# A change to a kernel

A Trainium2 kernel in raw Bass. Each change is traced through the code before it is run; then its result is given, and at the end why.

## The inputs

From the reference program:

~~~python
D_MODEL = 1024
BATCH = 1
SEQ = 256
DEPTH = 2
DEC_BATCH = 1
DEC_SEQ = 64
PAST_LEN = 512
CHUNK = 64
N_HEADS = 8
HEAD_DIM = 64
D_ATTN = N_HEADS * HEAD_DIM
IDX_HEADS = 8
IDX_DIM = 64
TOPK_MAX = 256
D_CONF = 512
CONF_WIDTH = 31
D_SC = 512
SC_WIDTH = 3
N_BRANCH = 3
D_BRANCH = 512
D_FF = 2816
N_EXPERTS = 8
TOP_K_EXPERTS = 2
D_FF_EXPERT = 1408
N_DENSE = (DEPTH + 1) // 2
N_MOE = DEPTH // 2
EPS = 1e-6
SPLIT_SIZES = (D_ATTN, HEAD_DIM, HEAD_DIM, IDX_HEADS * IDX_DIM, IDX_DIM, IDX_HEADS,
               2 * D_CONF, 3 * D_SC, N_BRANCH * D_MODEL)
D_IN = D_ATTN + 2 * HEAD_DIM + IDX_HEADS * IDX_DIM + IDX_DIM + IDX_HEADS + 2 * D_CONF + 3 * D_SC + N_BRANCH * D_MODEL
kernel_name = "streaming_hybrid_dsa_conformer_shortconv"
~~~

The reference program's inputs, by name, type and shape:

~~~text
x_prompt: float32 [1, 256, 1024]
x_sample: float32 [1, 64, 1024]
cache_k: float32 [2, 1, 512, 64]
cache_v: float32 [2, 1, 512, 64]
cache_idx_k: float32 [2, 1, 512, 64]
state_conv_conformer: float32 [2, 1, 30, 512]
state_conv_short: float32 [2, 1, 2, 512]
c_prompt: float32 [1, 1024]
c_sample: float32 [1, 1024]
w_ada: float32 [2, 1024, 6144]
b_ada: float32 [2, 6144]
g_norm_mix: float32 [2, 1024]
g_norm_ffn: float32 [2, 1024]
w_in: float32 [2, 1024, 6856]
w_dw_conf: float32 [2, 31, 512]
b_dw_conf: float32 [2, 512]
ln_conf_g: float32 [2, 512]
ln_conf_b: float32 [2, 512]
w_dw_short: float32 [2, 3, 512]
w_branch: float32 [2, 3, 512, 1024]
w_out: float32 [2, 1024, 1024]
w_ffn_in: float32 [1, 1024, 5632]
w_ffn_out: float32 [1, 2816, 1024]
w_router: float32 [1, 1024, 8]
b_router: float32 [1, 8]
w_exp_in: float32 [1, 8, 1024, 2816]
w_exp_out: float32 [1, 8, 1408, 1024]
g_final: float32 [1024]
~~~

## The kernel

This version passes the check below. Parts that the changes do not touch are left out, as marked.

~~~python
from contextlib import ExitStack
import numpy as np
import concourse.bass as bass
from concourse import mybir
F32 = mybir.dt.float32
U32 = mybir.dt.uint32
I32 = mybir.dt.int32
ALU = mybir.AluOpType
ACT = mybir.ActivationFunctionType
AX = mybir.AxisListType.X
P = 128
D = 1024
DC = D // P
TP, TS = 256, 64
T = TP + TS
TW = T + TS
DEPTH = 2
# ... lines 18 to 20 left out
NH, HD = 8, 64
# ... lines 22 to 27 left out
DFF, DFE, NE = 2816, 1408, 8
FC, EC = DFF // P, DFE // P
# ... lines 30 to 41 left out
TAKEN = float(np.float32(-3e38))
# ... lines 43 to 45 left out
UC_P, UC_S = CH, 2 * CH + TP
US_P, US_S = SH, 2 * SH + TP
R_BADA, R_GMIX, R_GFFN, R_BDW, R_LNG, R_LNB, R_WSH, R_GFIN, R_C = 0, 48, 56, 64, 68, 72, 76, 88, 96
# ... lines 49 to 54 stand in the diff
    stages = [("ada", 0, 24, 0), ("ada", 1, 24, 0)]
    for l in range(DEPTH):
        stages += [("qkv", l, 7, 0), ("glu", l, 4, 1), ("cxs", l, 4, 1), ("bgate", l, 2, 0), ("gates", l, 12, 0),
                   ("short", l, 4, 1), ("attn", l, 4, 1), ("conf", l, 4, 1), ("out", l, 4, 1)]
# ... lines 59 to 65 stand in the diff
        t += count * uses_tmp
    return first, tmp
def build(nc, x_prompt, x_sample, cache_k, cache_v, cache_idx_k, state_conv_conformer, state_conv_short,
# ... lines 69 to 72 left out
    first, tmp_before = plan()
    ADA_CHUNKS = 2 * 24
    with ExitStack() as ctx:
        def sb(name, shape, dt=F32):
            return ctx.enter_context(nc.sbuf_tensor(name, shape, dt))
        def sem(name):
            return ctx.enter_context(nc.semaphore(name))
        xT = sb("xT", [P, DC, T])
        hT = sb("hT", [P, DC, T])
        tok = sb("tok", [P, 3 * D])
# ... lines 83 to 103 left out
        tmp = sb("tmp", [P, 2, 2, T])
# ... lines 105 to 108 left out
        vec = sb("vec", [P, DEPTH, NROWS])
        dwc = sb("dwc", [P, DEPTH, CW * BC])
        cT = sb("cT", [P, DC, 2])
        mods = sb("mods", [P, DEPTH, 48, 2])
        gain = sb("gain", [P, DEPTH, 2, DC, 2])
        hist = sb("hist", [P, DEPTH, BC, CH + SH])
        ident = sb("ident", [P, P])
        ones = sb("ones", [P, P])
        top8 = sb("top8", [P, 8])
        iws = sb("iws", [P, 3, NH])
        nmax = sb("nmax", [P, 2])
        psums = sb("psums", [P, 2])
# ... lines 121 to 128 stand in the diff
        comb = sb("comb", [P, 3, NE])
        comb2 = sb("comb2", [P, NE])
        rsc = sb("rsc", [P, 8])
# ... lines 132 to 142 stand in the diff
        confT = qT
        shortT = u_short[:, :, :].rearrange("p a b -> p (a b)")[:, 0:BC * T].rearrange("p (a b) -> p a b", a=BC)
        rel = merged[:, :, :].rearrange("p a b -> p (a b)")[:, 0:1920].rearrange("p (a b) -> p a b", a=2)
        sq = merged
        acc = merged
        mmp = ctx.enter_context(nc.psum_tensor("mmp", [P, 4, 512], F32))
        lg = ctx.enter_context(nc.psum_tensor("lg", [P, 1024], F32))
        px = ctx.enter_context(nc.psum_tensor("px", [P, 512], F32))
        py = ctx.enter_context(nc.psum_tensor("py", [P, 512], F32))
        consts_ready = sem("consts_ready")
        w_full = [sem(f"w_full{i}") for i in range(SLOTS)]
        chunk_done = sem("chunk_done")
        pair_evac = sem("pair_evac")
        tmp_ready = sem("tmp_ready")
        tmp_free = sem("tmp_free")
# ... lines 158 to 161 left out
        pro_tr = sem("pro_tr")
        pro_copied = sem("pro_copied")
        c_ready = sem("c_ready")
        mods_ready = sem("mods_ready")
# ... lines 166 to 201 left out
        hid_ready = sem("hid_ready")
        rt_done = sem("rt_done")
# ... lines 204 to 211 stand in the diff
        y_stored = sem("y_stored")
        dve_step = sem("dve_step")
        pool_step = sem("pool_step")
        w3 = {"in": w_in.rearrange("l (c p) n -> l p c n", p=P),
              "ada": w_ada.rearrange("l (c p) n -> l p c n", p=P),
# ... lines 217 to 222 left out
        def slot_view(slot, k, n):
            return ring[:, slot, 0:k * n].rearrange("p (k n) -> p k n", k=k)
# ... lines 225 to 228 left out
        def _(sp):
            def load(n, parts, it=None, per=SLOTS):
                if it is not None:
                    sp.wait_ge(chunk_done, it * per + (n - SLOTS + 1))
                elif n >= SLOTS:
                    sp.wait_ge(chunk_done, n - SLOTS + 1)
                assert len(parts) == 2
                for dst, src in parts:
                    sp.dma_start(dst, src).then_inc(w_full[n % SLOTS], 16)
            def halves(v, src, k):
                return [(v[:, 0:k // 2], src[:, 0:k // 2]), (v[:, k // 2:k], src[:, k // 2:k])]
            def cols(n, src, c0, k=DC, width=2 * P):
                return halves(slot_view(n % SLOTS, k, width), src[:, :, c0:c0 + width], k)
            def two_blocks(n, src, ca, cb, k=DC):
                v = slot_view(n % SLOTS, k, 2 * P)
                return [(v[:, :, 0:P], src[:, :, ca:ca + P]), (v[:, :, P:2 * P], src[:, :, cb:cb + P])]
# ... lines 245 to 258 left out
            for l in range(DEPTH):
# ... lines 260 to 290 left out
                if l % 2 == 0:
                    n0 = first["ffn_in", l]
                    with sp.Fori(0, FC // SLOTS) as it:
                        for k in range(SLOTS):
                            load(n0 + k, dyn_two(n0 + k, w3["ffn_in"][l // 2], it * (SLOTS * P) + P * k, DFF), it)
                    for k in range(FC - FC % SLOTS, FC):
                        load(n0 + k, two_blocks(n0 + k, w3["ffn_in"][l // 2], P * k, DFF + P * k))
                    n0 = first["ffn_out", l]
                    with sp.Fori(0, DC // SLOTS) as it:
                        for k in range(SLOTS):
# ... lines 301 to 321 stand in the diff
            for l in range(DEPTH):
                pool.wait_ge(pro_copied, 14)
# ... lines 324 to 329 left out
                for stage, buf, op, os in (("glu", u_conf, UC_P, UC_S), ("cxs", u_short, US_P, US_S)):
                    for j in range(BC):
                        t = tmp_before[stage, l] + j
                        pool.wait_ge(tmp_ready, t + 1)
# ... lines 334 to 337 left out
                        nc.gpsimd.sem_inc(tmp_free, 1)
        @block.tensor
        def _(pe):
            def group(out, pairs, **kw):
                for i, (a, b) in enumerate(pairs):
                    ins = nc.tensor.matmul(out, a, b, start=(i == 0), stop=(i == len(pairs) - 1), **kw)
                return ins
            def w_wait(n, it=None):
                if it is None:
                    pe.wait_ge(w_full[n % SLOTS], 32 * (n // SLOTS + 1))
                else:
                    pe.wait_ge(w_full[n % SLOTS], it * 32 + 32 * (n // SLOTS + 1))
# ... lines 350 to 355 left out
            def pair_chunk(n, rhs, k=DC, blocks=((0, P), (P, P)), it=None, each=None, width=2 * P):
# ... lines 357 to 365 left out
                ins.then_inc(chunk_done, 1)
            def norm_sums(k):
                pe.wait_ge(sq_ready, k + 1)
                group(py[:, 0:T], [(ones[:], sq[:, c, :]) for c in range(DC)]).then_inc(sum_ready, 1)
            def h_rhs(i):
                return hT[:, i, :]
            def h_each(k):
                return lambda i: pe.wait_ge(h_ready, DC * k + i + 1)
            batch = [0]
            def pro(trs):
                b = batch[0]
                batch[0] += 1
                if b >= 4:
                    pe.wait_ge(pro_copied, b - 3)
# ... lines 380 to 386 stand in the diff
                               (b[:, P:P + CW * BC], vrows[0:CW * BC, l, 1, :], CW * BC)])
            pe.wait_ge(x_loaded, 32)
            for t in range(3):
                m = P if t < 2 else TS
                for g in range(2):
                    pro(lambda b: [(b[:, j * P:j * P + m], x_tok[0:m, t, (4 * g + j) * P:(4 * g + j + 1) * P], m)
                                   for j in range(4)])
            pe.wait_ge(caches_loaded, 16 * 14)
            for l in range(DEPTH):
                for m in range(2):
                    pro(lambda b: [(b[:, j * P:(j + 1) * P], craw[:, l, m, j, :], P) for j in range(4)])
# ... lines 398 to 415 stand in the diff
                pair_chunk(n, h_rhs, blocks=((0, P),), width=P, each=h_each(2 * l))
                pair_chunk(n + 1, h_rhs, blocks=((0, P),), width=P)
# ... lines 418 to 421 left out
                pe.wait_ge(pair_evac, n + 3 - ADA_CHUNKS + 1)
                for t in range(3):
                    bank = (lg[:, 0:512], lg[:, 512:1024], px)[t]
# ... lines 425 to 449 left out
                for s, (buf, c0, w) in enumerate(((u_conf, UC_P + TP - CH, CH), (u_conf, UC_S + TS - CH, CH),
                                                  (u_short, US_P + TP - SH, SH), (u_short, US_S + TS - SH, SH))):
                    bank = (lg[:, 0:512], lg[:, 512:1024], px, py)[s]
# ... lines 453 to 536 left out
                if l % 2 == 0:
# ... lines 538 to 543 left out
                    n0 = first["ffn_in", l]
# ... lines 545 to 549 left out
                    pe.wait_ge(hid_ready, FC)
# ... lines 551 to 553 left out
                else:
                    for c in range(DC):
                        pe.wait_ge(h_ready, DC * (2 * l + 1) + c + 1)
                    pe.wait_ge(router_loaded, 32)
                    for t in range(3):
                        m = P if t < 2 else TS
                        ts = slice(t * P, t * P + m)
# ... lines 561 to 593 stand in the diff
                t, g = b // 2, b % 2
                m = P if t < 2 else TS
                if b >= 4:
                    pe.wait_ge(y_copied, b - 3)
                for j in range(4):
                    ins = nc.tensor.transpose(mmp[0:m, b % 4, j * P:(j + 1) * P], hT[:, 4 * g + j, t * P:t * P + m],
                                              ident[:])
                ins.then_inc(y_tr, 1)
        @block.scalar
        def _(act):
            copy = nc.scalar.copy
# ... lines 605 to 615 left out
            act.dma_start(x_tok[:, 0:2, :], x_prompt[0].rearrange("(t p) d -> p t d", p=P)).then_inc(x_loaded, 16)
            act.dma_start(x_tok[0:TS, 2, :], x_sample[0]).then_inc(x_loaded, 16)
            for l in range(DEPTH):
                for m, cache in enumerate((cache_k, cache_idx_k)):
                    src = cache[l, 0].rearrange("(k p) d -> p k d", p=P)
                    for r in range(2):
                        act.dma_start(craw[:, l, m, :, r * HD:(r + 1) * HD], src).then_inc(caches_loaded, 16)
# ... lines 623 to 625 left out
            act.dma_start(wr[:], w_router[0].rearrange("(c p) e -> p c e", p=P)).then_inc(router_loaded, 16)
            act.dma_start(br[:], b_router[0:1, :]).then_inc(router_loaded, 16)
            act.wait_ge(pro_copied, 1)
# ... lines 629 to 634 stand in the diff
                act.wait_ge(ms_ready, k + 1)
                nc.scalar.activation(std[:], var[:], ACT.Sqrt).then_inc(std_ready, 1)
                for c in range(DC):
                    act.wait_ge(xn_ready, DC * k + c + 1)
                    for s, ts in enumerate((slice(0, TP), slice(TP, T))):
                        b = shift_of(c, s)
                        ins = nc.scalar.activation(hT[:, c, ts], hT[:, c, ts], ACT.Identity, scale=gain_of(c, s),
                                                   bias=0.0 if b is None else b)
                    ins.then_inc(h_ready, 1)
            def chunk_wait(n, it=None, per=SLOTS):
                act.wait_ge(chunk_done, n + 1 if it is None else it * per + (n + 1))
            def pair(n, b, m=P):
                return mmp[0:m, 2 * (n % 2) + b, 0:T]
            def to_tmp(n, t, f0, f1, it=None):
                chunk_wait(n, it)
                if it is not None:
                    act.wait_ge(tmp_free, it * SLOTS + (t - 1))
                elif t >= 2:
                    act.wait_ge(tmp_free, t - 1)
                ins = nc.scalar.activation(tmp[:, t % 2, 0, :], pair(n, 0), f0)
                if f1 is not None:
                    ins = nc.scalar.activation(tmp[:, t % 2, 1, :], pair(n, 1), f1)
                ins.then_inc(tmp_ready, 1)
                act.wait_ge(tmp_ready, (t + 1) if it is None else it * SLOTS + (t + 1))
                act.sem_inc(pair_evac, 1)
            for l in range(DEPTH):
                def gain_of(which):
                    return lambda c, s: gain[:, l, which, c, s:s + 1]
# ... lines 663 to 669 stand in the diff
                copy(kT[:, 0:T], pair(n, 0))
                copy(kT[:, T:TW], pair(n, 0)[:, TP:T])
                copy(kTs[:, l, PAST:NKS], pair(n, 0)[:, TP:T]).then_inc(pair_evac, 1)
                n += 1
                chunk_wait(n)
                copy(ikT[:, 0:T], pair(n, 0))
                copy(ikT[:, T:TW], pair(n, 0)[:, TP:T])
                copy(ikTs[:, l, PAST:NKS], pair(n, 0)[:, TP:T]).then_inc(pair_evac, 1)
                for j in range(2):
# ... lines 679 to 682 left out
                    ins.then_inc(pair_evac, 1)
# ... lines 684 to 688 left out
                for t in range(3):
                    act.wait_ge(kv_tr, 3 * l + t + 1)
                    bank = (lg[:, 0:512], lg[:, 512:1024], px)[t]
# ... lines 692 to 785 left out
                for c in range(BC):
                    ins = nc.scalar.activation(confT[:, c, :], hT[:, c, :], ACT.Silu,
                                               scale=vec[:, l, R_LNG + c:R_LNG + c + 1],
                                               bias=vec[:, l, R_LNB + c:R_LNB + c + 1])
# ... lines 790 to 794 left out
                if l % 2 == 0:
                    n0, t0 = first["ffn_in", l], tmp_before["ffn_in", l]
# ... lines 797 to 799 left out
                    for k in range(FC - FC % SLOTS, FC):
                        to_tmp(n0 + k, t0 + k, ACT.Silu, ACT.Copy)
                    n0, t0 = first["ffn_out", l], tmp_before["ffn_out", l]
                    with act.Fori(0, DC // SLOTS) as it:
                        for k in range(SLOTS):
                            to_tmp(n0 + k, t0 + k, ACT.Copy, None, it)
                else:
# ... lines 807 to 827 stand in the diff
                if t < 2:
                    act.dma_start(y_prompt[0, t * P:(t + 1) * P, :], x_tok[:, t, :]).then_inc(y_stored, 16)
                else:
                    act.dma_start(y_sample[0], x_tok[0:TS, t, :]).then_inc(y_stored, 16)
            act.wait_ge(y_stored, 48)
            act.wait_ge(stored, 16 * 10 * DEPTH)
        @block.vector
        def _(dve):
            V = nc.vector
            steps = [0]
            def link(ins):
                steps[0] += 1
                ins.then_inc(dve_step, 1)
                dve.wait_ge(dve_step, steps[0])
            b = 0
            def pro(dst, src):
                nonlocal b
                dve.wait_ge(pro_tr, b + 1)
                if not isinstance(dst, list):
                    dst, src = [dst], [src]
                for i, (d, s) in enumerate(zip(dst, src)):
                    ins = V.tensor_copy(d, s(mmp[:, b % 4, :]))
                ins.then_inc(pro_copied, 1)
                b += 1
            for l in range(DEPTH):
                dve.wait_ge(pro_tr, b + 1)
                link(V.tensor_copy(vec[:, l, :], mmp[:, b % 4, 0:NROWS]))
                V.tensor_copy(dwc[:, l, :], mmp[:, b % 4, P:P + CW * BC]).then_inc(pro_copied, 1)
                b += 1
            for t in range(3):
                m = P if t < 2 else TS
# ... lines 859 to 861 left out
            for l in range(DEPTH):
                for dst in (kTs, ikTs):
# ... lines 864 to 879 stand in the diff
                V.tensor_scalar(var[:], py[:, 0:T], 1.0 / D, EPS, ALU.mult, ALU.add).then_inc(ms_ready, 1)
                dve.wait_ge(std_ready, k + 1)
                link(V.reciprocal(rstd[:], std[:]))
                for c in range(DC):
                    V.tensor_tensor(hT[:, c, :], xT[:, c, :], rstd[:], ALU.mult).then_inc(xn_ready, 1)
# ... lines 885 to 887 left out
            for l in range(DEPTH):
# ... lines 889 to 904 left out
                for a, z, k in score_areas:
                    for r in range(k // 8):
                        src = score if r == 0 else work
# ... lines 908 to 1017 left out
                if l % 2 == 0:
                    t0 = tmp_before["ffn_in", l]
                    def gate_up(t, f, wait_to):
                        dve.wait_ge(tmp_ready, wait_to)
                        V.tensor_tensor(f, tmp[:, t % 2, 0, :], tmp[:, t % 2, 1, :], ALU.mult).then_inc(hid_ready, 1)
                    with dve.Fori(0, FC // SLOTS) as it:
                        for k in range(SLOTS):
                            f = hid[:, bass.ds(it * SLOTS + k, 1), :].rearrange("p a t -> p (a t)")
                            gate_up(t0 + k, f, it * SLOTS + (t0 + k + 1))
                            dve.wait_ge(hid_ready, it * SLOTS + (k + 1))
                            dve.sem_inc(tmp_free, 1)
                    for k in range(FC - FC % SLOTS, FC):
                        gate_up(t0 + k, hid[:, k, :], t0 + k + 1)
                        dve.wait_ge(hid_ready, k + 1)
                        dve.sem_inc(tmp_free, 1)
                    t0 = tmp_before["ffn_out", l]
                    for k in range(DC):
                        dve.wait_ge(tmp_ready, t0 + k + 1)
                        add_to_x(k, tmp[:, (t0 + k) % 2, 0, :], 1).then_inc(tmp_free, 1)
# ... lines 1037 to 1045 stand in the diff
                        link(V.max(out=top8[0:m, :], in_=rl[0:m, t, :]))
                        link(V.max_index(out=idx_u[0:m, :], in_max=top8[0:m, :], in_values=rl[0:m, t, :]))
# ... lines 1048 to 1085 stand in the diff
                dve.sem_inc(x_ready, 1)
            norm(4)
            for b in range(6):
                t, g = b // 2, b % 2
                m = P if t < 2 else TS
                dve.wait_ge(y_tr, b + 1)
                V.tensor_copy(x_tok[0:m, t, g * 512:(g + 1) * 512], mmp[0:m, b % 4, :]).then_inc(y_copied, 1)
# ... lines 1093 to 1115 left out
~~~

## The check

Each version is built for the chip and then run in the instruction-level simulator with its race detector on. The run must end, and the outputs must be finite and agree with the reference within bounds. A version can fail by a data race, a semaphore race, a deadlock, NaN or inf, wrong values, a read of memory that it has not written, or a refusal by the build. The simulator fills memory that was never written with NaN and refuses most reads of bytes that still belong to an earlier tile.

## Change 1, to the kernel above

~~~diff
--- before.py
+++ after.py
@@ -49,6 +49,9 @@
 NROWS = 112
 SLOTS = 4
 SLOT = 2 * EC * P
+NP = (2 * T - NE) // P + NE
+CPP = 18
+GW = (512, 512, DFE - 1024)
 NUNITS = 12
 def plan():
     first, tmp, n, t = {}, {}, 0, 0
@@ -59,7 +62,7 @@
         if l % 2 == 0:
             stages += [("ffn_in", l, FC, 1), ("ffn_out", l, DC, 1)]
         else:
-            stages += [("moe", l, 16, 1)]
+            stages += [("moe", l, CPP, 0)]
     for name, l, count, uses_tmp in stages:
         first[name, l], tmp[name, l] = n, t
         n += count
@@ -121,8 +124,11 @@
         prec = sb("prec", [P, 2])
         wr = sb("wr", [P, DC, NE])
         br = sb("br", [1, NE])
-        iota_i = sb("iota_i", [P, NE], I32)
-        iota_f = sb("iota_f", [P, NE])
+        iota_i = sb("iota_i", [P, P], I32)
+        iota_f = sb("iota_f", [P, P])
+        upper = sb("upper", [P, P])
+        pass_i = sb("pass_i", [P, NP + 2], I32)
+        wslot = sb("wslot", [P, 1])
         idx_u = sb("idx_u", [P, 8], U32)
         idx_f = sb("idx_f", [P, 8])
         rl = sb("rl", [P, 3, NE])
@@ -132,11 +138,30 @@
         x_tok = tok[:, :].rearrange("p (t d) -> p t d", t=3)
         st_out = tok[:, 0:4 * DB].rearrange("p (s d) -> p s d", s=4)
         kvtok = tok[:, 4 * DB:4 * DB + 3 * 328].rearrange("p (t d) -> p t d", t=3)
-        comb_bc = tok[:, 0:NE * T].rearrange("p (e t) -> p e t", e=NE)
+        h_tok = x_tok
         wide_flat = wide[:, :, :].rearrange("p a b -> p (a b)")
         vrows = wide_flat[:, 0:DEPTH * 256].rearrange("p (l m c) -> p l m c", l=DEPTH, m=2)
+        modrow = wide_flat[:, 4608:4608 + DEPTH * 1536].rearrange("p (l n) -> p l n", l=DEPTH)
         craw = wide_flat[:, 512:512 + DEPTH * 1024].rearrange("p (l m k c) -> p l m k c", l=DEPTH, m=2, k=4)
         hraw = wide_flat[:, 2560:2560 + DEPTH * 1024].rearrange("p (l m c) -> p l m c", l=DEPTH, m=2)
+        xg = wide_flat[:, 0:1024].rearrange("p (c s) -> p c s", c=DC)
+        hid_tok = wide_flat[:, 1024:1024 + DFE]
+        hidT = wide_flat[:, 2432:2432 + DFE].rearrange("p (f s) -> p f s", f=EC)
+        y = wide_flat[:, 3840:4864]
+        S = wide_flat[:, 4864:5248].rearrange("p (t s) -> p t s", t=3)
+        ST = wide_flat[:, 5248:5248 + T]
+        NPT = NP + 1
+        small = wide_flat[:, 5600:7680]
+        def table(at, *dims):
+            n = int(np.prod(dims))
+            v = small[:, at:at + n]
+            return v if len(dims) == 1 else v.rearrange("p (a b) -> p a b", a=dims[0])
+        member, rank = table(0, 3, NE), table(24, 3, NE)
+        count, npass, cum = table(48, NE), table(56, NE), table(64, NE)
+        ended, picked = table(80, NPT, NE), table(192, NPT, NE)
+        pass_e, pass_start, pass_base = table(304, NPT), table(320, NPT), table(336, NPT)
+        prod = small[:, 360:360 + 3 * NPT * NE].rearrange("p (t a e) -> p t a e", t=3, a=NPT)
+        row_rank, row_in, row_w = table(700, 3, NPT), table(740, 3, NPT), table(780, 3, NPT)
         gates = wide
         hid = wide
         attnT = iqT[:, :, 0:T]
@@ -204,8 +229,24 @@
         rt_d = sem("rt_d")
         rt_e = sem("rt_e")
         comb_ready = sem("comb_ready")
-        cb_done = sem("cb_done")
-        cb_copied = sem("cb_copied")
+        ada_evac = sem("ada_evac")
+        mod_tr = sem("mod_tr")
+        ht_tr = sem("ht_tr")
+        ht_copied = sem("ht_copied")
+        rank_done = sem("rank_done")
+        tables_ready = sem("tables_ready")
+        s_ready = sem("s_ready")
+        xg_done = sem("xg_done")
+        xg_ready = sem("xg_ready")
+        silu_ready = sem("silu_ready")
+        hg_ready = sem("hg_ready")
+        hid_tr = sem("hid_tr")
+        hidT_ready = sem("hidT_ready")
+        st2_tr = sem("st2_tr")
+        st2_ready = sem("st2_ready")
+        yslot_ready = sem("yslot_ready")
+        sc2_done = sem("sc2_done")
+        sc2_added = sem("sc2_added")
         y_ready = sem("y_ready")
         y_tr = sem("y_tr")
         y_copied = sem("y_copied")
@@ -301,21 +342,37 @@
                             load(n0 + k, dyn_cols(n0 + k, w3["ffn_out"][l // 2], it * (SLOTS * P) + P * k, FC, P), it)
                 else:
                     n0 = first["moe", l]
-                    with sp.Fori(0, NE) as e:
+                    sp.wait_ge(tables_ready, 1)
+                    total = sp.value_load(pass_i[0:1, NP + 1:NP + 2], min_val=5, max_val=NP)
+                    with sp.Fori(0, total) as p:
+                        e = sp.value_load(pass_i[0:1, bass.ds(p, 1)], min_val=0, max_val=NE - 1)
                         win_e = w3["exp_in"][l // 2, bass.ds(e, 1)].rearrange("e p c n -> (e p) c n")
                         wout_e = w3["exp_out"][l // 2, bass.ds(e, 1)].rearrange("e p c n -> (e p) c n")
-                        for k in range(EC):
-                            load(n0 + k, two_blocks(n0 + k, win_e, P * k, DFE + P * k), e, 16)
-                        for k in range(4):
-                            n = n0 + EC + k
-                            load(n, cols(n, wout_e, 2 * P * k, EC), e, 16)
+                        k = 0
+                        for g, w in enumerate(GW):
+                            for c0 in (512 * g, DFE + 512 * g):
+                                for r in range(0, DC, 4):
+                                    v = slot_view((n0 + k) % SLOTS, 4, w)
+                                    load(n0 + k, halves(v, win_e[:, r:r + 4, c0:c0 + w], 4), p, 20)
+                                    k += 1
+                        for f in range(0, EC, 2):
+                            m = min(2, EC - f)
+                            v = slot_view((n0 + k) % SLOTS, m, D)
+                            src = wout_e[:, f:f + m, :]
+                            load(n0 + k, [(v[:, :, h * 512:(h + 1) * 512], src[:, :, h * 512:(h + 1) * 512])
+                                          for h in range(2)], p, 20)
+                            k += 1
         @block.gpsimd
         def _(pool):
             nc.gpsimd.memset(ident[:], 0.0).then_inc(pool_step, 1)
             nc.gpsimd.memset(ones[:], 1.0).then_inc(consts_ready, 1)
             nc.gpsimd.memset(u_conf[:, :, 0:CH], 0.0).then_inc(consts_ready, 1)
-            nc.gpsimd.iota(iota_i[:], pattern=[[1, NE]], base=0, channel_multiplier=0).then_inc(pool_step, 1)
-            pool.wait_ge(pool_step, 2)
+            nc.gpsimd.memset(modrow, 0.0).then_inc(consts_ready, 1)
+            nc.gpsimd.memset(upper[:], 1.0).then_inc(pool_step, 1)
+            nc.gpsimd.iota(iota_i[:], pattern=[[1, P]], base=0, channel_multiplier=0).then_inc(pool_step, 1)
+            pool.wait_ge(pool_step, 3)
+            nc.gpsimd.affine_select(out=upper[:], in_=upper[:], compare_op=ALU.is_gt, fill=0.0, base=0,
+                                    pattern=[[1, P]], channel_multiplier=-1).then_inc(consts_ready, 1)
             nc.gpsimd.tensor_copy(iota_f[:], iota_i[:]).then_inc(consts_ready, 1)
             nc.gpsimd.affine_select(out=ident[:], in_=ident[:], compare_op=ALU.not_equal, fill=1.0, base=0,
                                     pattern=[[-1, P]], channel_multiplier=1).then_inc(consts_ready, 1)
@@ -380,7 +437,7 @@
                 for out, in_, k in trs(mmp[:, b % 4, :]):
                     ins = nc.tensor.transpose(out, in_, ident[0:k, 0:k])
                 ins.then_inc(pro_tr, 1)
-            pe.wait_ge(consts_ready, 4)
+            pe.wait_ge(consts_ready, 6)
             pe.wait_ge(rows_loaded, 16 * 26)
             for l in range(DEPTH):
                 pro(lambda b: [(b[:, 0:NROWS], vrows[0:NROWS, l, 0, :], NROWS),
@@ -398,18 +455,26 @@
                 pro(lambda b: [(b[:, j * 32:j * 32 + CH], hraw[0:CH, l, 0, j * P:(j + 1) * P], CH) for j in range(4)]
                     + [(b[:, j * 32 + CH:j * 32 + 32], hraw[0:SH, l, 1, j * P:(j + 1) * P], SH) for j in range(4)])
             pe.wait_ge(c_ready, 1)
-            def ada_chunk(n, out, it):
-                w_wait(n, it)
-                v = slot_view(n % SLOTS, DC, 2 * P)
-                for b in range(2):
-                    ins = group(out(b), [(v[:, i, b * P:(b + 1) * P], cT[:, i, :]) for i in range(DC)])
-                ins.then_inc(chunk_done, 1)
-            for l in range(DEPTH):
-                acc_bank = (px, py)[l]
+            pe.wait_ge(pro_copied, 14)
+            for l in range(DEPTH):
                 n0 = first["ada", l]
                 with pe.Fori(0, 24 // SLOTS) as it:
                     for k in range(SLOTS):
-                        ada_chunk(n0 + k, lambda b: acc_bank[:, bass.ds(it * (4 * SLOTS) + (4 * k + 2 * b), 2)], it)
+                        n = n0 + k
+                        w_wait(n, it)
+                        pe.wait_ge(ada_evac, it * SLOTS + (n + 1))
+                        v = slot_view(n % SLOTS, DC, 2 * P)
+                        ins = group(mmp[32 * k:32 * k + 2, k, 0:2 * P], [(cT[:, i, :], v[:, i, :]) for i in range(DC)])
+                        ins.then_inc(chunk_done, 1)
+                pe.wait_ge(ada_evac, n0 + 24 + SLOTS)
+                for b in range(3):
+                    bank = (lg[:, 0:512], lg[:, 512:1024], px)[b]
+                    if l:
+                        pe.wait_ge(mods_ready, 1)
+                    for q in range(4):
+                        ins = nc.tensor.transpose(bank[:, q * P:(q + 1) * P],
+                                                  modrow[:, l, (4 * b + q) * P:(4 * b + q + 1) * P], ident[:])
+                    ins.then_inc(mod_tr, 1)
             for l in range(DEPTH):
                 norm_sums(2 * l)
                 n = first["qkv", l]
@@ -561,33 +626,101 @@
                         ins = group(px[0:m, t * NE:(t + 1) * NE],
                                     [(hT[:, c, ts], wr[:, c, :]) for c in range(DC)] + [(ones[0:1, 0:m], br[0:1, :])])
                     ins.then_inc(rt_done, 1)
+                    for b in range(6):
+                        t, g = b // 2, b % 2
+                        m = P if t < 2 else TS
+                        if b >= 4:
+                            pe.wait_ge(ht_copied, b - 3)
+                        for j in range(4):
+                            ins = nc.tensor.transpose(mmp[0:m, b % 4, j * P:(j + 1) * P],
+                                                      hT[:, 4 * g + j, t * P:t * P + m], ident[:])
+                        ins.then_inc(ht_tr, 1)
                     pe.wait_ge(comb_ready, 1)
-                    for e in range(NE):
-                        if e >= 2:
-                            pe.wait_ge(cb_copied, e - 1)
-                        o = (e % 2) * 512
-                        for t in range(3):
-                            m = P if t < 2 else TS
-                            ins = nc.tensor.matmul(lg[:, o + t * P:o + t * P + m],
-                                                   comb[0:m, t, e:e + 1].broadcast_to([m, P]), ident[0:m, 0:m],
-                                                   start=True, stop=True)
-                        ins.then_inc(cb_done, 1)
+                    rows = (P, P, TS)
+                    for t in range(3):
+                        m = rows[t]
+                        group(py[0:m, t * NE:(t + 1) * NE], [(upper[0:m, 0:m], member[0:m, t, :])]
+                              + [(ones[:, 0:m], member[:, b, :]) for b in range(t)])
+                    group(py[:, 3 * NE:4 * NE], [(ones[0:rows[t], :], member[0:rows[t], t, :])
+                                                 for t in range(3)]).then_inc(rank_done, 1)
+                    pe.wait_ge(tables_ready, 1)
+                    total = pe.value_load(pass_i[0:1, NP + 1:NP + 2], min_val=5, max_val=NP)
+                    def gather():
+                        for c in range(DC):
+                            ins = group(lg[:, c * P:(c + 1) * P],
+                                        [(h_tok[0:rows[t], t, c * P:(c + 1) * P], S[0:rows[t], t, :])
+                                         for t in range(3)])
+                        ins.then_inc(xg_done, 1)
+                    scatter_banks = (lg[:, 0:T], lg[:, 512:512 + T], px[:, 0:T], py[:, 0:T])
+                    def scatter(done):
+                        for c in range(DC):
+                            if c >= 4:
+                                pe.wait_ge(sc2_added, done + (c - 3))
+                            nc.tensor.matmul(scatter_banks[c % 4], y[:, c * P:(c + 1) * P], ST, start=True,
+                                             stop=True).then_inc(sc2_done, 1)
+                    def hid_transposes(b):
+                        bank = (px, py, px)[b]
+                        for f in range(4 * b, min(4 * b + 4, EC)):
+                            ins = nc.tensor.transpose(bank[:, (f % 4) * P:(f % 4 + 1) * P],
+                                                      hid_tok[:, f * P:(f + 1) * P], ident[:])
+                        ins.then_inc(hid_tr, 1)
+                    pe.wait_ge(ht_copied, 6)
+                    pe.wait_ge(s_ready, 1)
+                    gather()
                     n0 = first["moe", l]
-                    with pe.Fori(0, NE) as e:
-                        for k in range(15):
+                    with pe.Fori(0, total) as p:
+                        def weights(k):
+                            fills = 5 if k % 4 < 2 else 4
                             n = n0 + k
-                            fills = 4 if n % SLOTS != (n0 + 15) % SLOTS else 3
-                            pe.wait_ge(w_full[n % SLOTS], e * (32 * fills) + 32 * (n // SLOTS + 1))
-                            pe.wait_ge(pair_evac, e * 15 + (n - ADA_CHUNKS - (k > 0)))
-                            kk, src = (DC, hT) if k < EC else (EC, hid)
-                            v = slot_view(n % SLOTS, kk, 2 * P)
-                            for b in range(2):
-                                for i in range(kk):
-                                    if k == EC and b == 0:
-                                        pe.wait_ge(hid_ready, e * EC + (FC + i + 1))
-                                    ins = nc.tensor.matmul(mmp[:, 2 * (k % 2) + b, 0:T], v[:, i, b * P:(b + 1) * P],
-                                                           src[:, i, :], start=(i == 0), stop=(i == kk - 1))
-                            ins.then_inc(chunk_done, 1 if k < 14 else 2)
+                            pe.wait_ge(w_full[n % SLOTS], p * (32 * fills) + 32 * (n // SLOTS + 1))
+                            return (n0 + k) % SLOTS
+                        pe.wait_ge(xg_ready, p + 1)
+                        k = 0
+                        for g, w in enumerate(GW):
+                            for role in range(2):
+                                bank = mmp[:, 2 * (g % 2) + role, 0:w]
+                                if role == 0:
+                                    if g == 1:
+                                        pe.wait_ge(yslot_ready, p + 1)
+                                    else:
+                                        pe.wait_ge(hg_ready, p * 3 + 1) if g == 2 else pe.wait_ge(yslot_ready, p + 1)
+                                for r in range(0, DC, 4):
+                                    v = slot_view(weights(k), 4, w)
+                                    for i in range(4):
+                                        ins = nc.tensor.matmul(bank, xg[:, r + i, :], v[:, i, :],
+                                                               start=(r + i == 0), stop=(r + i == DC - 1))
+                                    ins.then_inc(chunk_done, 1)
+                                    k += 1
+                            if g == 0:
+                                scatter(p * DC)
+                                pe.wait_ge(sc2_added, p * DC + DC)
+                                for t in range(3):
+                                    ins = nc.tensor.transpose(py[:, t * P:t * P + rows[t]], S[0:rows[t], t, :],
+                                                              ident[0:rows[t], 0:rows[t]])
+                                group(px[:, 0:1], [(S[0:rows[t], t, :], row_w[0:rows[t], t, bass.ds(p, 1)])
+                                                   for t in range(3)]).then_inc(st2_tr, 1)
+                        pe.wait_ge(st2_ready, p + 1)
+                        pe.wait_ge(hg_ready, p * 3 + 2)
+                        hid_transposes(0)
+                        hid_transposes(1)
+                        pe.wait_ge(s_ready, p + 2)
+                        gather()
+                        pe.wait_ge(hg_ready, p * 3 + 3)
+                        pe.wait_ge(hidT_ready, p * 3 + 1)
+                        hid_transposes(2)
+                        for f0 in range(0, EC, 2):
+                            v = slot_view(weights(k), min(2, EC - f0), D)
+                            for f in range(f0, min(f0 + 2, EC)):
+                                if f % 4 == 0:
+                                    pe.wait_ge(hidT_ready, p * 3 + (f // 4 + 1))
+                                for h in range(2):
+                                    ins = nc.tensor.matmul(mmp[:, 2 + h, :], hidT[:, f, :],
+                                                           v[:, f - f0, h * 512:(h + 1) * 512],
+                                                           start=(f == 0), stop=(f == EC - 1))
+                            ins.then_inc(chunk_done, 1 if f0 + 2 < EC else 3)
+                            k += 1
+                    pe.wait_ge(yslot_ready, total + 1)
+                    scatter(total * DC)
             norm_sums(4)
             pe.wait_ge(h_ready, DC * 5)
             for b in range(6):
@@ -629,6 +762,15 @@
             for s in range(2):
                 ins = nc.scalar.activation(cT[:, :, s], vec[:, 0, R_C + 8 * s:R_C + 8 * s + 8], ACT.Silu)
             ins.then_inc(c_ready, 1)
+            act.wait_ge(consts_ready, 6)
+            act.sem_inc(ada_evac, SLOTS)
+            for l in range(DEPTH):
+                n0 = first["ada", l]
+                with act.Fori(0, 24 // SLOTS) as it:
+                    for k in range(SLOTS):
+                        act.wait_ge(chunk_done, it * SLOTS + (n0 + k + 1))
+                        rows = slice(32 * k, 32 * k + 2)
+                        copy(modrow[rows, l, bass.ds(it * 256, 256)], mmp[rows, k, 0:256]).then_inc(ada_evac, 1)
             def norm(k, gain_of, shift_of):
                 act.wait_ge(x_ready, k + 1)
                 nc.scalar.activation(sq[:], xT[:], ACT.Square).then_inc(sq_ready, 1)
@@ -663,7 +805,7 @@
                 def shift_of(which):
                     return lambda c, s: mods[:, l, 24 * which + c, s:s + 1]
                 if l == 0:
-                    act.wait_ge(mods_ready, 1)
+                    act.wait_ge(mods_ready, DEPTH)
                 norm(2 * l, gain_of(0), shift_of(0))
                 n = first["qkv", l]
                 chunk_wait(n)
@@ -807,21 +949,44 @@
                     act.wait_ge(rt_d, 1)
                     nc.scalar.activation(rsc[:, 3:6], rsc[:, 0:3], ACT.Exp).then_inc(rt_e, 1)
                     act.wait_ge(stored, 16 * 10 * DEPTH)
-                    for e in range(NE):
-                        act.wait_ge(cb_done, e + 1)
-                        copy(comb_bc[:, e, :], lg[:, (e % 2) * 512:(e % 2) * 512 + T]).then_inc(cb_copied, 1)
-                    n0, t0 = first["moe", l], tmp_before["moe", l]
-                    with act.Fori(0, NE) as e:
-                        for k in range(15):
-                            t = t0 + k
-                            act.wait_ge(chunk_done, e * 16 + (n0 + k + 1))
-                            act.wait_ge(tmp_free, e * 15 + (t - (k > 0)))
-                            nc.scalar.activation(tmp[:, k % 2, 0, :], mmp[:, 2 * (k % 2), 0:T],
-                                                 ACT.Silu if k < EC else ACT.Copy)
-                            nc.scalar.activation(tmp[:, k % 2, 1, :], mmp[:, 2 * (k % 2) + 1, 0:T],
-                                                 ACT.Copy).then_inc(tmp_ready, 1)
-                            act.wait_ge(tmp_ready, e * 15 + (t + 1))
-                            act.sem_inc(pair_evac, 1)
+                    for b in range(6):
+                        t, g = b // 2, b % 2
+                        m = P if t < 2 else TS
+                        act.wait_ge(ht_tr, b + 1)
+                        copy(h_tok[0:m, t, g * 512:(g + 1) * 512], mmp[0:m, b % 4, :]).then_inc(ht_copied, 1)
+                    act.wait_ge(tables_ready, 1)
+                    total = act.value_load(pass_i[0:1, NP + 1:NP + 2], min_val=5, max_val=NP)
+                    def gathered():
+                        copy(xg, lg[:, :].rearrange("p (c s) -> p c s", c=DC)).then_inc(xg_ready, 1)
+                    def hid_copy(b):
+                        w = min(4, EC - 4 * b)
+                        copy(hidT[:, 4 * b:4 * b + w, :],
+                             (px, py, px)[b][:, 0:w * P].rearrange("p (f s) -> p f s", f=w)).then_inc(hidT_ready, 1)
+                    act.wait_ge(xg_done, 1)
+                    gathered()
+                    n0 = first["moe", l]
+                    with act.Fori(0, total) as p:
+                        for g, w in enumerate(GW):
+                            act.wait_ge(chunk_done, p * 20 + (n0 + 4 * g + 2))
+                            nc.scalar.activation(hid_tok[:, 512 * g:512 * g + w], mmp[:, 2 * (g % 2), 0:w],
+                                                 ACT.Silu).then_inc(silu_ready, 1)
+                            if g == 0:
+                                act.wait_ge(st2_tr, p + 1)
+                                copy(ST, py[:, 0:T])
+                                copy(wslot[:], px[:, 0:1]).then_inc(st2_ready, 1)
+                        for b in range(2):
+                            act.wait_ge(hid_tr, p * 3 + (b + 1))
+                            hid_copy(b)
+                        act.wait_ge(xg_done, p + 2)
+                        gathered()
+                        act.wait_ge(hid_tr, p * 3 + 3)
+                        hid_copy(2)
+                        act.wait_ge(chunk_done, p * 20 + (n0 + 20))
+                        act.wait_ge(st2_ready, p + 1)
+                        for h in range(2):
+                            ins = nc.scalar.activation(y[:, h * 512:(h + 1) * 512], mmp[:, 2 + h, :], ACT.Copy,
+                                                       scale=wslot[:, 0:1])
+                        ins.then_inc(yslot_ready, 1)
             norm(4, lambda c, s: vec[:, 0, R_GFIN + c:R_GFIN + c + 1], lambda c, s: None)
             for t in range(3):
                 act.wait_ge(y_copied, 2 * (t + 1))
@@ -864,16 +1029,22 @@
                     pro(dst[:, l, 0:PAST], lambda s: s)
                 pro(hist[:, l, :, :], lambda s: s[:, 0:P].rearrange("p (j t) -> p j t", j=4))
             for l in range(DEPTH):
-                dve.wait_ge(chunk_done, first["ada", l] + 24)
-                bank = (px, py)[l]
-                bias = vec[:, l, R_BADA:R_BADA + 48].unsqueeze(2).broadcast_to([P, 48, 2])
-                link(V.tensor_tensor(mods[:, l, :, :], bank[:, 0:96].rearrange("p (j s) -> p j s", s=2), bias, ALU.add))
+                for b in range(3):
+                    dve.wait_ge(mod_tr, 3 * l + b + 1)
+                    bank = (lg[:, 0:512], lg[:, 512:1024], px)[b].rearrange("p (q g w) -> p q g w", q=4, g=4)
+                    for q in range(4):
+                        i, h = (4 * b + q) // 2, q % 2
+                        j = slice(8 * i + h, 8 * i + h + 7, 2)
+                        ins = V.tensor_tensor(mods[:, l, j, :], bank[:, q, :, 0:2],
+                                              vec[:, l, R_BADA:R_BADA + 48][:, j].unsqueeze(2).broadcast_to([P, 4, 2]),
+                                              ALU.add)
+                link(ins)
                 for w, r in ((0, R_GMIX), (1, R_GFFN)):
                     link(V.tensor_scalar(gain[:, l, w, :, :], mods[:, l, 24 * w + 8:24 * w + 16, :], 1.0, None, ALU.add))
                     link(V.tensor_tensor(gain[:, l, w, :, :], gain[:, l, w, :, :],
                                          vec[:, l, r:r + 8].unsqueeze(2).broadcast_to([P, DC, 2]), ALU.mult))
+                dve.sem_inc(mods_ready, 1)
             dve.wait_ge(pro_copied, 14)
-            dve.sem_inc(mods_ready, 1)
             dve.sem_inc(x_ready, 1)
             def norm(k):
                 dve.wait_ge(sum_ready, k + 1)
@@ -1037,9 +1208,8 @@
                     dve.wait_ge(tmp_free, t0 + DC)
                 else:
                     dve.wait_ge(rt_done, 1)
-                    link(V.memset(comb[:], 0.0))
+                    link(V.memset(small, 0.0))
                     link(V.memset(rsc[:], 0.0))
-                    tops = []
                     for t in range(3):
                         m = P if t < 2 else TS
                         link(V.tensor_copy(rl[0:m, t, :], px[0:m, t * NE:(t + 1) * NE]))
@@ -1048,38 +1218,87 @@
                         link(V.tensor_copy(idx_f[0:m, 2 * t:2 * t + 2], idx_u[0:m, 0:2]))
                         link(V.tensor_tensor(rsc[0:m, t:t + 1], top8[0:m, 1:2], top8[0:m, 0:1], ALU.subtract))
                     dve.sem_inc(rt_d, 1)
+                    iota8 = iota_f[:, 0:NE]
+                    for t in range(3):
+                        m = P if t < 2 else TS
+                        link(V.tensor_scalar(member[0:m, t, :], iota8[0:m, :], idx_f[0:m, 2 * t:2 * t + 1], None,
+                                             ALU.is_equal))
+                        link(V.tensor_scalar(comb2[0:m, :], iota8[0:m, :], idx_f[0:m, 2 * t + 1:2 * t + 2], None,
+                                             ALU.is_equal))
+                        link(V.tensor_tensor(member[0:m, t, :], member[0:m, t, :], comb2[0:m, :], ALU.add))
+                    dve.sem_inc(comb_ready, 1)
                     dve.wait_ge(rt_e, 1)
+                    link(V.memset(comb[:], 0.0))
                     link(V.tensor_scalar(rsc[:, 0:3], rsc[:, 3:6], 1.0, None, ALU.add))
                     link(V.reciprocal(rsc[:, 0:3], rsc[:, 0:3]))
                     link(V.tensor_tensor(rsc[:, 3:6], rsc[:, 3:6], rsc[:, 0:3], ALU.mult))
                     for t in range(3):
                         m = P if t < 2 else TS
-                        link(V.tensor_scalar(comb[0:m, t, :], iota_f[0:m, :], idx_f[0:m, 2 * t:2 * t + 1],
+                        link(V.tensor_scalar(comb[0:m, t, :], iota8[0:m, :], idx_f[0:m, 2 * t:2 * t + 1],
                                              rsc[0:m, t:t + 1], ALU.is_equal, ALU.mult))
-                        link(V.tensor_scalar(comb2[0:m, :], iota_f[0:m, :], idx_f[0:m, 2 * t + 1:2 * t + 2],
+                        link(V.tensor_scalar(comb2[0:m, :], iota8[0:m, :], idx_f[0:m, 2 * t + 1:2 * t + 2],
                                              rsc[0:m, 3 + t:4 + t], ALU.is_equal, ALU.mult))
                         link(V.tensor_tensor(comb[0:m, t, :], comb[0:m, t, :], comb2[0:m, :], ALU.add))
-                    dve.sem_inc(comb_ready, 1)
+                    dve.wait_ge(rank_done, 1)
+                    link(V.tensor_copy(rank, py[:, 0:3 * NE].rearrange("p (t e) -> p t e", t=3)))
+                    link(V.tensor_copy(count, py[:, 3 * NE:4 * NE]))
+                    link(V.tensor_scalar(npass, count, 0.5, None, ALU.is_gt))
+                    for more in range(1, (T + P - 1) // P):
+                        link(V.tensor_scalar(cum, count, P * more + 0.5, None, ALU.is_gt))
+                        link(V.tensor_tensor(npass, npass, cum, ALU.add))
+                    link(V.tensor_tensor_scan(cum, ones[:, 0:NE], npass, 0.0, ALU.mult, ALU.add))
+                    pass_no = iota_f[:, 0:NPT]
+                    def over_e(ap):
+                        return ap.unsqueeze(2).broadcast_to([P, NPT, NE])
+                    def over_p(ap):
+                        return ap.unsqueeze(1).broadcast_to([P, NPT, NE])
+                    link(V.tensor_tensor(ended, over_p(cum), over_e(pass_no), ALU.is_le))
+                    link(V.tensor_reduce(pass_e, ended, AX, ALU.add))
+                    link(V.tensor_tensor(picked, ended, over_p(npass), ALU.mult))
+                    link(V.tensor_reduce(pass_start, picked, AX, ALU.add))
+                    link(V.tensor_tensor(pass_base, pass_no, pass_start, ALU.subtract))
+                    link(V.tensor_scalar(pass_base, pass_base, float(P), -1.0, ALU.mult, ALU.add))
+                    link(V.tensor_copy(pass_i[:, 0:NPT], pass_e))
+                    link(V.tensor_copy(pass_i[:, NPT:NPT + 1], cum[:, NE - 1:NE]))
+                    link(V.tensor_tensor(picked, over_p(iota8), over_e(pass_e), ALU.is_equal))
+                    for dst, src in ((row_rank, rank), (row_in, member), (row_w, comb)):
+                        for t in range(3):
+                            link(V.tensor_tensor(prod[:, t], picked, over_p(src[:, t, :]), ALU.mult))
+                        link(V.tensor_reduce(dst, prod, AX, ALU.add))
+                    base3 = pass_base.unsqueeze(1).broadcast_to([P, 3, NPT])
+                    link(V.tensor_tensor(row_rank, row_rank, base3, ALU.subtract))
+                    link(V.tensor_tensor(row_rank, row_rank, row_in, ALU.mult))
+                    link(V.tensor_scalar(row_rank, row_rank, -1.0, None, ALU.add))
+                    dve.sem_inc(tables_ready, 1)
+                    total = dve.value_load(pass_i[0:1, NP + 1:NP + 2], min_val=5, max_val=NP)
+                    def select_slots(p):
+                        for t in range(3):
+                            r = row_rank[:, t, 0:1] if p is None else row_rank[:, t, bass.ds(p + 1, 1)]
+                            ins = V.tensor_scalar(S[:, t, :], iota_f[:], r, None, ALU.is_equal)
+                        ins.then_inc(s_ready, 1)
+                    select_slots(None)
+                    link(V.memset(ST, 0.0))
                     link(V.memset(acc[:], 0.0))
-                    dve.wait_ge(cb_copied, NE)
-                    t0 = tmp_before["moe", l]
-                    with dve.Fori(0, NE) as e:
-                        for k in range(EC):
-                            dve.wait_ge(tmp_ready, e * 15 + (t0 + k + 1))
-                            V.tensor_tensor(hid[:, k, :], tmp[:, k % 2, 0, :], tmp[:, k % 2, 1, :],
-                                            ALU.mult).then_inc(hid_ready, 1)
-                            dve.wait_ge(hid_ready, e * EC + (FC + k + 1))
-                            dve.sem_inc(tmp_free, 1)
-                        cb = comb_bc[:, bass.ds(e, 1), :].broadcast_to([P, 2, T])
-                        for k in range(4):
-                            dve.wait_ge(tmp_ready, e * 15 + (t0 + EC + k + 1))
-                            both = tmp[:, (EC + k) % 2, :, :]
-                            V.tensor_tensor(both, both, cb, ALU.mult).then_inc(dve_step, 1)
-                            dve.wait_ge(dve_step, e * 4 + (steps[0] + k + 1))
-                            dst = acc[:, 2 * k:2 * k + 2, :]
-                            V.tensor_tensor(dst, dst, both, ALU.add).then_inc(tmp_free, 1)
-                    steps[0] += 4 * NE
-                    dve.wait_ge(tmp_free, t0 + 15 * NE)
+                    V.memset(y, 0.0).then_inc(yslot_ready, 1)
+                    def add_scattered(c, done):
+                        bank = (lg[:, 0:T], lg[:, 512:512 + T], px[:, 0:T], py[:, 0:T])[c % 4]
+                        dve.wait_ge(sc2_done, done + (c + 1))
+                        V.tensor_tensor(acc[:, c, :], acc[:, c, :], bank, ALU.add).then_inc(sc2_added, 1)
+                    n0 = first["moe", l]
+                    with dve.Fori(0, total) as p:
+                        for g, w in enumerate(GW):
+                            if g == 1:
+                                for c in range(DC):
+                                    add_scattered(c, p * DC)
+                                dve.wait_ge(st2_tr, p + 1)
+                                select_slots(p)
+                            dve.wait_ge(chunk_done, p * 20 + (n0 + 4 * g + 4))
+                            dve.wait_ge(silu_ready, p * 3 + (g + 1))
+                            h = hid_tok[:, 512 * g:512 * g + w]
+                            V.tensor_tensor(h, h, mmp[:, 2 * (g % 2) + 1, 0:w], ALU.mult).then_inc(hg_ready, 1)
+                    for c in range(DC):
+                        add_scattered(c, total * DC)
+                    dve.wait_ge(sc2_added, total * DC + DC)
                     for j in range(DC):
                         ins = add_to_x(j, acc[:, j, :], 1)
                     link(ins)
~~~

### Trace

1. Hunks in order.
- Constants: NP, CPP=18, GW=(512,512,384). `plan()`: moe becomes 18 chunks, no tmp.
- SBUF: `iota_i`/`iota_f` widen; new `upper`, `pass_i`, `wslot`; new views of `wide` and `tok`.
- Semaphores: `cb_*` go, 18 arrive.
- SP: dynamic loop over passes, 18 loads each.
- Pool: zeroes `modrow`, builds `upper`; `consts_ready` reaches 6.
- PE: ada into mmp rows 32k, transposes of `modrow`; moe becomes rank, gather, FFN, scatter.
- ACT: ada evacuation, `mods_ready` DEPTH, moe copies.
- DVE: mods from transposes, tables, `select_slots`, scatter adds.

2. Views. NP=(640-8)//128+8=12, NPT=13. In `wide_flat`: xg 0-1024, hid_tok to 2432, hidT to 3840, y to 4864, S to 5248, ST to 5568, small 5600-7680. Inside small, prod spans 360-672, and row_rank/row_in/row_w take 39 each at 700, 740, 780. No overlap. modrow 4608-7680 starts where hraw ends (2560+2048). SBUF growth is about 1.5 KiB; the total cannot be formed.

3. Pool. Are six increments real? ones, u_conf, modrow, upper's select, iota_f and ident give 6. `pool_step` gets ident, upper and iota before `pool.wait_ge(pool_step, 3)`, so each in-place select follows its memset. `upper` keeps j-p>0: a strict triangle, so ranks are exclusive. Other users of these two semaphores in left-out lines cannot be judged.

4. Ada. `mmp[32 * k:32 * k + 2, k, 0:2 * P]` has M=2 and starts at 0/32/64/96, the column tile positions the Trainium skill's TensorE page names; each k has its own bank. ACT first adds 4. The PE wait is it*4+n+1: trip 0 waits 1..4; trip 1, k=0 waits 5, which is one copy; l=1, k=0 waits 25, which is 21 copies, so slot 0's last copy has landed. After the loop, n0+28 means all 24 are copied. Earlier mmp prologue reads are closed by `pe.wait_ge(pro_copied, 14)`, and 2+6+4+2=14.

5. Mods layout. Chunk 4it+k, half h is block 2(4it+k)+h. Transposed column block 4b+q has i=(4b+q)//2, h=q%2, and groups of 32 give k; `slice(8 * i + h, 8 * i + h + 7, 2)` picks 8i+h+{0,2,4,6}: equal. The last is 41..47, inside 48. Unused rows are zero from Pool's memset. For l=1 the banks are rewritten after `mods_ready` 1, which follows DVE's linked add. ACT then waits for DEPTH, so norm 0 sees both layers.

6. Slots. n0: 48, plus 45+30 for layer 0, plus 45 for layer 1, is 168; 168%4=0. k%4<2 gives 5 fills (k=0,4,8,12,16), otherwise 4: `fills` matches. `chunk_done` per pass: 12+5+3=20. Pass 1, k=0 waits 20+165=185, exactly after k=16 (168+17); k=1 waits 186, which only the jump of 3 after k=17 reaches. k=3 waits 188. The views hold at most 2048 of 2816 columns.

7. Routing reads. Is `rank` read where t=2 wrote only 64 rows? `V.tensor_copy(rank, py[:, 0:3 * NE]...)` covers 128 rows; rows 64-127 keep norm sums written over all of py[:,0:T], so they are finite. `member` is zero there from `memset(small)`, so row_in=0 and row_rank becomes -1: no slot matches. The groups in py run one after another; per the skill's PSUM page a start clears bits, not data, so finished columns stand.

8. Tables. npass compares with 0.5, 128.5 and 256.5, enough for 320. total lies in 5..12. pass_e counts experts whose cum<=pass. pass_base is 128*(pass-start)-1, and (rank-base)*in-1 is rank-128k, or -1. The total goes into column 13=NP+1, the column loaded. Every step is linked before `dve.sem_inc(tables_ready, 1)`, which SP, PE and ACT await. Index p+1 at most 12 is inside 13.

9. h_tok. PE's transposes into mmp lost the `pair_evac` wait. Earlier readers fed tmp, then x, `x_ready`, norm and `h_ready`, all of which PE awaited before the router. ACT's writes into `tok` follow `act.wait_ge(stored, ...)`. Rows 64+ of block 2 are never read, since `rows[2]`=TS.

10. PE against ACT/DVE in a pass. Banks 0,1 for g=0: on pass 0 `ht_copied` 6 closes; later, hg_ready 3p+3 of the previous pass. g=2 waits hg_ready 3p+1. Banks 2,3 for g=1: `yslot_ready` p+1 covers the earlier y reads; the out product follows hg_ready 3p+3. Scatter into lg follows xg_ready p+1; into px/py it follows hidT_ready 3 and 2 of the pass before, met at f=8 and f=4. c>=4 waits for the matching add.

11. S and ST. After sc2_added p*8+8, PE transposes S into py and puts a matmul group of S with the weights into px, then st2_tr. ACT copies ST and wslot; DVE overwrites S only after st2_tr p+1. `hid_transposes(0)` waits st2_ready before reusing px. Gather waits s_ready p+2 (1 from the first call, one per pass). Transpose 2 reuses px after hidT_ready 3p+1.

12. Deadlock? PE scatter c=4 needs a DVE add; DVE must first finish g=0, needing ACT's silu from chunk_done +2 and PE's four chunks, all before the scatter. ACT's st2_tr wait needs only PE and DVE then. ACT's xg_done p+2 precedes its third hid copy, and PE gathers before that transpose: the same order.

13. Cross-pass acc. Does DVE read acc[:,c] with no self-wait? `dve.wait_ge(st2_tr, p + 1)` follows PE's wait for all eight adds, so the next pass is ordered; the tail has its own sc2_added wait.

14. Last trip. With total=12, select uses index 12; S is zero, so the extra gather is zero. The final scatter waits yslot_ready total+1; ACT's `gathered()` precedes that y write in its strict FIFO, so lg is free. Final x_tok writes follow y_tr, behind the last gather on PE. The y memset gives yslot_ready 1 before any ACT increment can occur.

15. Weighing: no failing line is found. The riskiest new access is the reuse of px/py/lg among scatter, hid transposes and gather, closed by st2_ready, hidT_ready and sc2_added. What remains is builder acceptance of row-96 output and dynamic scalar columns, and the unseen semaphore users. The forecast is a pass.

Verdict before the run: it passes the check (chance of passing: 77 in 100).

### Result

The version passed the check.

## Why change 1 passed

A near version failed with a data race:

~~~text
PsumBankConflict: PSUM bank conflict (core 0): DVE READ(mmp) and the earlier PE WRITE(mmp) both use PSUM bank 0, partitions 0-31, and nothing orders them: the earlier instruction is PE instruction #66 and engine DVE is only synchronized with PE instructions through #52.
Prior Instruction I-1050 :  PE Matmult out=[dt.float32@mmp_set:[[2048, 2], [1, 256]]] in=[dt.float32@ring_set+1280:[[11264, 128], [1, 256]], dt.float32@cT_set+10:[[16, 128], [1, 2]]] start_tensor_calc=False stop_tensor_calc=False tile_size=(128, 32) tile_position=(0, 0) 
[cut]
~~~

From that version to this one:

~~~diff
--- before.py
+++ after.py
@@ -456,4 +456,5 @@
                     + [(b[:, j * 32 + CH:j * 32 + 32], hraw[0:SH, l, 1, j * P:(j + 1) * P], SH) for j in range(4)])
             pe.wait_ge(c_ready, 1)
+            pe.wait_ge(pro_copied, 14)
             for l in range(DEPTH):
                 n0 = first["ada", l]
@@ -462,12 +463,9 @@
                         n = n0 + k
                         w_wait(n, it)
-                        if l == 0:
-                            pe.wait_ge(ada_evac, it * SLOTS + 1) if k == 0 else None
-                        else:
-                            pe.wait_ge(ada_evac, it * SLOTS + (n - SLOTS + 2))
+                        pe.wait_ge(ada_evac, it * SLOTS + (n + 1))
                         v = slot_view(n % SLOTS, DC, 2 * P)
                         ins = group(mmp[32 * k:32 * k + 2, k, 0:2 * P], [(cT[:, i, :], v[:, i, :]) for i in range(DC)])
                         ins.then_inc(chunk_done, 1)
-                pe.wait_ge(ada_evac, n0 + 25)
+                pe.wait_ge(ada_evac, n0 + 24 + SLOTS)
                 for b in range(3):
                     bank = (lg[:, 0:512], lg[:, 512:1024], px)[b]
@@ -766,5 +764,5 @@
             ins.then_inc(c_ready, 1)
             act.wait_ge(consts_ready, 6)
-            act.sem_inc(ada_evac, 1)
+            act.sem_inc(ada_evac, SLOTS)
             for l in range(DEPTH):
                 n0 = first["ada", l]
~~~

The easiest place to break is the switch of the ada matmuls from px/py to `mmp`, whose four banks the prologue transposes were still using. In `pro`, batch b waits `pro_copied` b-3 only from b=4 on, so the last batch, 13, waits 10. That covers the copies of batches 0 to 9. Batches 10 to 13 lie in banks 2, 3, 0 and 1 and may still be unread by DVE when the ada loop starts.

The line `pe.wait_ge(pro_copied, 14)` closes all four: 2+6+4+2 copies have been made. The near version lacked it. Its `c_ready` wait follows from ACT, which had awaited only `pro_copied` 1, so DVE's late copies stayed unordered. The other lines that differ change `ada_evac`, which only ACT raises; they order PE against ACT's copies and not against this DVE read.

The message names PE instruction #66, a matmul with 2 rows and 256 columns using `cT`, in bank 0, partitions 0-31: the k=0 ada write. Its counts identify the unordered DVE read. Batches 0 to 11 make 4+24+20 transposes, batch 12's four end at #52 and batch 13's eight at #60, so #66 is the sixth ada matmul, which reads `cT` at offset 10. DVE synchronized through #52 has awaited batch 12 and no more, so the read is batch 12's copy out of bank 0; the copy of batch 8, the earlier one in that bank, was covered by batch 12's own wait for `pro_copied` 9.

The message gives the checker's rule. The skill's PSUM page agrees: two engines must not use one bank × quadrant at once. In the passing kernel before the change, ada wrote px and py, away from `mmp`.

The trace in hindsight. The forecast was right. Step 4 decided it: it asked about "Earlier mmp prologue reads" and closed them with `pro_copied` 14, counted as 2+6+4+2; the near version's run shows that line is needed. Step 15 ranked the px/py/lg reuse as riskiest, though the near failure lay in `mmp`. Step 9's account of the earlier `mmp` readers rests partly on left-out lines, and step 3 left unseen semaphore users open. The pass settles, for the build and simulator, step 15's doubts about row-96 output and dynamic scalar columns; on a chip they are not run.

To carry over. When a change moves matmul output into PSUM banks that an earlier phase rotates through, count which of the last batches the rotation's own waits leave uncopied, and look for a wait covering all of them before the first new write.
